# A change to a kernel

A Trainium2 kernel in raw Bass. Each change is traced through the code before it is run; then its result is given, and at the end why.

## The inputs

From the reference program:

~~~python
D_MODEL = 1024
BATCH = 1
SEQ = 256
DEPTH = 2
HEAD_DIM = 64
N_A_LAYERS = DEPTH // 2
N_B_LAYERS = DEPTH - N_A_LAYERS
MEM_LEN = 256
MEM_HEADS = 4
MEM_W = MEM_HEADS * HEAD_DIM
CONV_W = D_MODEL - MEM_W
CONV_K = 31
NSA_HEADS = (D_MODEL - MEM_W) // HEAD_DIM
NSA_W = NSA_HEADS * HEAD_DIM
NSA_KV_GROUPS = 2
HEADS_PER_GROUP = NSA_HEADS // NSA_KV_GROUPS
CMP_L = 32
CMP_STRIDE = 16
CMP_HID = 256
SEL_L = 64
N_SEL = 16
WIN = 512
Q_BLOCK = 128
D_FF = 4 * D_MODEL
KV_W = 6 * NSA_KV_GROUPS * HEAD_DIM
A_IN_W = 2 * CONV_W + MEM_W
B_IN_W = NSA_W + MEM_W + 3 * NSA_HEADS
DEPTH_2 = 1
SB_HEADS = 8
SB_HEAD_DIM = 64
MLA_HEADS = 8
QK_NOPE_DIM = 64
QK_ROPE_DIM = 32
V_HEAD_DIM = 64
Q_LORA_RANK = 256
KV_LORA_RANK = 128
SB_WIDTH = SB_HEADS * SB_HEAD_DIM
MLA_WIDTH = MLA_HEADS * V_HEAD_DIM
D_MIX = SB_WIDTH + MLA_WIDTH
IN_COLS = 3 * SB_WIDTH + Q_LORA_RANK + KV_LORA_RANK + QK_ROPE_DIM
D_FF_2 = 2816
CONV_WIDTH = 3
PLE_DIM = 256
ROPE_THETA = 10000.0
NORM_EPS = 1e-6
def setup_inputs(seed=0):
    out = dict(first_inputs(seed))
    for name, value in second_inputs(seed + 1).items():
        if name != "x":
            out[name + "_2"] = value
    return out
def setup_inputs(seed=0):
    import zlib
    import numpy as np
    out = dict(_drawn_inputs(seed))
    spreads = {}
    factors = {'mem_norm_g': 6.416,
     'mem_q_norm_g': 8.0,
     'mem_k_norm_g': 8.0,
     'a_b_glu': 8.0,
     'a_dw_b': 4.307,
     'a_ln_b': 8.0,
     'b_gate_b': 35.692,
     'b_q_norm_g': 6.946,
     'k_norm_g': 7.826,
     'cmp_pe_k': 8.0,
     'cmp_pe_v': 3.367,
     'g_q_lat_2': 8.0,
     'g_kv_lat_2': 3.636,
     'g_grp_sb_2': 12.443,
     'g_grp_mla_2': 11.003,
     'g_post_mix_2': 2.67,
     'conv_b_2': 8.0,
     'g_post_ffn_2': 2.979,
     'g_ple_gate_2': 7.978,
     'b_ple_gate_2': 64.0,
     'g_post_ple_2': 3.126}
    for name, (base, spread) in spreads.items():
        noise = np.random.default_rng([zlib.crc32(name.encode()), seed]).standard_normal(out[name].shape)
        drawn = base * np.exp(spread * noise) if base else spread * noise
        out[name] = __import__('jax').numpy.asarray(drawn.astype(out[name].dtype))
    for name, factor in factors.items():
        out[name] = (out[name] * factor).astype(out[name].dtype)
    return out
~~~

## The kernel

This version passes the check below. Parts that the changes do not touch are left out, as marked.

~~~python
import math
from contextlib import ExitStack
import numpy as np
import concourse.bass as bass
from concourse import mybir
F32 = mybir.dt.float32
F32R = mybir.dt.float32r
BF16 = mybir.dt.bfloat16
I32 = mybir.dt.int32
ALU = mybir.AluOpType
ACT = mybir.ActivationFunctionType
X_AXIS = mybir.AxisListType.X
SEQ = 256
KD = 8
TT = SEQ // 128
# ... lines 16 to 23 left out
CONV_TILES = 6
# ... lines 25 to 43 left out
    def add(name, rows, columns, width=256, first=0, column=0):
# ... lines 45 to 78 left out
WEIGHT_BLOCKS = weight_blocks()
# ... lines 80 to 100 left out
        self.branch, self.tt, self.heads, self.outs = branch, tt, heads, outs
        self.group, self.first, self.last = group, first, last
# ... lines 103 to 105 left out
        self.tt, self.members = tt, members
# ... lines 107 to 110 left out
        self.tt, self.g, self.odd, self.covered, self.skipped = tt, g, odd, covered, skipped
        self.first, self.last = odd == 0, odd == 1
# ... lines 113 to 138 left out
        for tt in range(TT):
# ... lines 140 to 143 left out
        for tt in range(TT):
# ... lines 145 to 165 left out
def psum_tiles():
    out = []
    def linear(stage, n, first=0):
        out.extend((stage, t) for t in range(first, first + n) if psum_of(stage, t) == (stage, t))
    def normed(name, stage, n):
        linear(stage, 2)
        linear(f"{name}.stat", 1)
        linear(stage, 1, 2)
        linear(f"{name}.bc", 1)
        linear(stage, n - 3, 3)
# ... lines 176 to 182 stand in the diff
                normed(name, into, sizes[0] * per)
            elif n < len(sizes):
                linear(into, sizes[n] * per, KD * n * per)
            if n >= 1:
                linear(back, KD, KD * (n - 1))
    linear("a_in", 2)
    linear("mix0.stat", 1)
    linear("mix0.bc", 1)
    linear("a_in", 4, 2)
# ... lines 192 to 291 left out
    for w in range(n + 1):
# ... lines 293 to 296 left out
        if w == 0:
            linear("sb.stat", 1)
# ... lines 299 to 301 left out
    linear("o", 8)
    linear("ple", 1)
    linear("postmix.stat", 1)
# ... lines 305 to 321 stand in the diff
        out += [u.group for u in UNITS[kind] if u.last]
    out += [("nsa", tt, g) for tt in range(TT) for g in range(2)]
# ... lines 324 to 329 left out
WEIGHT_TILES = []
for _n, (_name, _r, _, _c, _) in enumerate(WEIGHT_BLOCKS):
# ... lines 332 to 335 left out
WEIGHTS_OF = {tile: w for w, (_, _, tile) in enumerate(WEIGHT_TILES)}
# ... lines 337 to 339 left out
    for w, (_, _, (stage, t)) in enumerate(WEIGHT_TILES):
# ... lines 341 to 353 left out
def build(nc, x_in, mem_in, p_in, pos_in, consts_in, weights_in, out):
    ctx = ExitStack()
    with ctx:
        def sb(name, shape, dt=F32):
            return ctx.enter_context(nc.sbuf_tensor(name, shape, dt))
        semaphores = {}
        def sem(name):
            if name not in semaphores:
                semaphores[name] = ctx.enter_context(nc.semaphore(name.replace(".", "_")))
            return semaphores[name]
# ... lines 364 to 381 left out
        sq = sb("sq", [128, KD, SEQ])
# ... lines 383 to 405 left out
        square_sum = sb("square_sum", [128, SEQ])
        unused_roots = sb("unused_roots", [128, 16])
# ... lines 408 to 417 left out
        ident_b = sb("ident_b", [128, 128], BF16)
        cbias_b = sb("cbias_b", [128, 128], BF16)
# ... lines 420 to 434 left out
        conv = hid[:, 4096:4096 + 1536].rearrange("p (c t) -> p c t", c=CONV_TILES)
        conv2 = q[:, 2:8, :]
        diagonals = [flatten(act32)[:, 0:1024], flatten(act32)[:, 1024:2048], flatten(q)[:, 1024:2048]]
# ... lines 438 to 441 left out
        cmp_fold, folded_rows = hid[:, 4608:4640], hid[:, 4672:4736]
# ... lines 443 to 479 left out
        def const(name, a=0, n=None):
            at, width = CONST_AT[name]
            return C[:, at + a:at + (width if n is None else a + n)]
        def block_done(eng, b):
            name, r, _, c, _ = WEIGHT_BLOCKS[b]
# ... lines 485 to 498 left out
        def raw_weights(w):
            b, half, _ = WEIGHT_TILES[w]
            n = 128 * WEIGHT_BLOCKS[b][2]
            return ring[:, b % RING, n * half:n * half + n], n
        def split_high(act, w):
# ... lines 504 to 509 left out
            src, n = raw_weights(w)
            nc.scalar.activation(split_hi[:, w % SPLIT, 0:n], src, ACT.Copy).then_inc(sem("high_parts"), 1)
        def split_low(eng, engine, w):
# ... lines 513 to 515 left out
            src, n = raw_weights(w)
# ... lines 517 to 525 left out
        def wait_tile(eng, *tile):
            eng.wait_ge(sem("psum_ready"), TILE[tile] + 1)
# ... lines 528 to 541 left out
        def bcast(ap, n):
            return ap.unsqueeze(2).to_broadcast([ap.shape[0], ap.shape[1], n])
# ... lines 544 to 548 left out
        HEAD_NORMS = {"qm0": 2, "mk0": 2, "mk1": 2, "ks": 2}
        inverted = ("mix0", "mem", "qm0", "mk0", "mk1", "mlp0", "mix1", "ks", "mlp1", "smix", "qlat", "kvlat", "sb",
                    "postmix", "ffn", "postffn", "plegate", "postple")
        summed = ("mix0", "mlp0", "mix1", "mlp1", "smix", "postmix", "postffn", "postple")
# ... lines 553 to 555 left out
        def wait_summed(eng, name):
            eng.wait_ge(sem("summed"), summed.index(name) + 1)
# ... lines 558 to 560 left out
        def _(sp_):
            def load(b):
                _, _, kts, _, width = WEIGHT_BLOCKS[b]
                sp_.dma_start(ring[:, b % RING, 0:kts * width], weights_in[b, :, 0:kts * width])\
# ... lines 565 to 571 stand in the diff
                sp_.wait_ge(sem(f"conv.shifted{n}"), 16)
                for s in range(SHIFTS):
                    width = SHIFTED_COLS if s < SHIFTS - 1 else SHIFTED_COLS - SHIFTS
                    sp_.dma_start(shifted[32 * s:32 * s + 32, n, :, 0:width],
                                  conv_rows[n][:, s:s + width].rearrange("(j c) t -> c j t", j=4)).then_inc(sem(f"conv.shifted{n}"), 16)
            for b in range(NBLOCKS):
# ... lines 578 to 584 left out
                elif b >= 1:
                    sp_.wait_ge(sem("x_in" if b == 1 else "consts_in"), 16)
                load(b)
            for t in range(0, KD, 2):
                sp_.wait_ge(sem("result"), t + 2)
                sp_.dma_start(out[:, SEQ * t:SEQ * t + 2 * SEQ], flat(x[:, t:t + 2, :])).then_inc(sem("stored"), 16)
            sp_.wait_ge(sem("stored"), 16 * (KD // 2))
        @block.tensor
        def _(pe):
            def take(*tile):
                n = TILE[tile]
                if n >= NPS:
                    pe.wait_ge(sem(f"bank_emptied{n % NPS}"), n // NPS)
                return banks[n % NPS]
# ... lines 599 to 601 left out
            def mm(dst, lhsT, rhs, start=True, stop=True):
                return nc.tensor.matmul(dst, lhsT, rhs, start=start, stop=stop)
            def ready(last):
                last.then_inc(sem("psum_ready"), 1)
            def product(dst, stationary, moving, start, stop):
                for n, (i, j) in enumerate(((0, 0), (0, 1), (1, 0))):
                    last = mm(dst, stationary[i], moving[j], start and n == 0, stop and n == 2)
                return last
            def split_tile(stage, t):
                w = WEIGHTS_OF[stage, t]
                low_ready(pe, w)
                kts = WEIGHT_BLOCKS[WEIGHT_TILES[w][0]][2]
                return [part[:, w % SPLIT, 0:128 * kts].rearrange("p (k c) -> p k c", k=kts)
                        for part in (split_hi, split_lo)], kts
# ... lines 616 to 627 left out
            def linear(stage, first, count, act, arriving=None, arrivals=KD):
                for t in range(first, first + count):
                    w, kts = split_tile(stage, t)
                    dst = take(stage, t)
                    for k in range(kts):
                        if arriving is not None and t == first and k < arrivals:
                            pe.wait_ge(sem(arriving), k + 1)
                        last = product(dst[:, 0:SEQ], [part[:, k, :] for part in w], [part[:, k, :] for part in act],
                                       k == 0, k == kts - 1)
                    ready(last)
            def linear_tokens(stage, first, count, act, tokens=range(TT)):
                for t in range(first, first + count, 2):
# ... lines 640 to 646 left out
                    for tt in tokens:
                        tok = slice(128 * tt, 128 * tt + 128)
                        for k in range(kts):
                            last = product(dst[:, 256 * tt:256 * tt + 256].rearrange("p (s c) -> p s c", s=2),
                                           [part[:, k, tok] for part in act], [part[:, :, k, :] for part in w],
                                           k == 0, k == kts - 1)
                    if TT - 1 in tokens:
                        ready(last)
# ... lines 655 to 664 stand in the diff
                                  k == 0, k == nt - 1)
                ready(last)
            def folded_stat(name):
                wait_summed(pe, name)
                dst = take(f"{name}.stat", 0)
                apart = name in last_apart
                for tt in range(TT):
                    last = mm(dst[:, tt:tt + 1], square_sum[:, 128 * tt:128 * tt + 128], const("ones", 0, 1),
                              tt == 0 or not apart, not apart)
                if apart:
                    pe.wait_ge(sem(f"{name}.squares"), KD)
# ... lines 676 to 679 left out
            def arriving_squares(name, dst, k):
                pe.wait_ge(sem(f"{name}.squares"), k + 1)
                for tt in range(TT):
                    last = mm(dst[:, tt:tt + 1], sq[:, k, 128 * tt:128 * tt + 128], const("ones", 0, 1),
                              k == 0 and tt == 0, k == KD - 1 and tt == TT - 1)
                if k == KD - 1:
# ... lines 686 to 693 stand in the diff
                    last = mm(dst[:, 128 * tt:128 * tt + 128], rc[:, c:c + 1].to_broadcast([128, 128]), const("ident"))
                ready(last)
# ... lines 696 to 700 left out
            def head_stat(name, first=0):
                nt = HEAD_NORMS[name]
                pe.wait_ge(sem(f"{name}.squares"), 1)
# ... lines 704 to 709 left out
            def head_bcast(name):
                nt = HEAD_NORMS[name]
# ... lines 712 to 724 left out
                return nc.tensor.transpose(dst, src, const("ident")[0:k, 0:k])
# ... lines 726 to 770 left out
            def mem_out_transposed(kind):
                for tt in range(TT):
                    pe.wait_ge(sem(f"{kind}.o"), tt + 1)
                    dst = take(f"{kind}.oT", tt)
                    for i in range(2):
# ... lines 776 to 782 stand in the diff
                for k in range(SHIFTED_TAPS):
                    live = slice(0, 32 * min(SHIFTS, TAPS - SHIFTS * k))
# ... lines 785 to 788 left out
            def query_heads_stat(name, first, count):
                dst = take(f"{name}.stat", 0)
# ... lines 791 to 795 left out
            def group_scores(n):
# ... lines 797 to 800 left out
                for i, (g, j) in enumerate(u.members):
# ... lines 802 to 804 left out
                    last = mm(both[:, :, 128 * u.tt:128 * u.tt + 128], ident_b[:, :], rows(cbias_b[:, :], 2), False, True)
                ready(last)
            def compressed_scores():
                pe.wait_ge(sem("kcmp"), 1)
                pe.wait_ge(sem("bf16_consts"), 1)
                for t in range(2, KD):
# ... lines 811 to 816 stand in the diff
                           kcmp_parts[:, :, 16 * (h // 6):16 * (h // 6) + 16], h == 0, False)
                    ready(mm(both[:, :, 0, :], ident_b[:, :], rows(cmpbias_b[:, 16 * tt:16 * tt + 16], 12), False, True))
            def compressed_transposed():
                pe.wait_ge(sem("cmp.scaled"), 1)
                dst = take("cmp.T", 0)
                for n in range(4):
                    last = transpose(dst[0:96, 128 * n:128 * n + 128], cmpp[:, n, :])
# ... lines 824 to 831 stand in the diff
                ready(last)
            def begin_outputs(burst):
# ... lines 834 to 837 left out
            def compressed_outputs(burst):
                dst = begin_outputs(burst)
                pe.wait_ge(sem("nsa.compressed_values"), 1)
                wait_emptied(pe, "cmp.T", 0)
# ... lines 842 to 844 left out
            def group_outputs(burst, branches, unit=None):
# ... lines 846 to 851 left out
                for branch in branches:
                    for k in range(kts):
# ... lines 854 to 862 left out
                        last = product(own_dst, [part[:, k, 2 * branch + burst.g, 64 * burst.odd:64 * burst.odd + 128]
# ... lines 864 to 866 left out
                if branch == 1 and unit in (None, 2):
# ... lines 868 to 873 stand in the diff
                group_scores(0)
# ... lines 875 to 895 left out
            projected = (act_hi, act_lo)
            def chunk_of(n):
                return [part[:, n % 2, :, :] for part in (hidden_hi, hidden_lo)]
# ... lines 899 to 908 stand in the diff
                        folded_stat(name)
                        linear_halves(into, 2, 1, act)
                        full_bcast(name)
                        linear_halves(into, 3, sizes[0] * per - 3, act)
                    elif n < len(sizes) and per == 1:
                        linear_halves(into, KD * n * per, sizes[n] * per, act)
                    elif n < len(sizes):
                        linear(into, KD * n * per, sizes[n] * per, act)
                    if n >= 1:
                        pe.wait_ge(sem(signal), KD * (n - 1) + sizes[n - 1])
                        linear_halves(back, KD * (n - 1), KD, hidden_parts[:, :, (n - 1) % 2, :, :])
            def block_ready(name, r=0):
                b = BLOCK_AT[name, r, 0]
# ... lines 922 to 927 stand in the diff
            full_bcast("mix0")
            linear("a_in", 2, 4, projected)
            pe.wait_ge(sem("mem.squares"), 1)
            dst = take("mem.sums", 0)
            for k in range(KD):
                j = k % 4
                last = mm(dst[32 * j:32 * j + 32, 0:SEQ], const("ones", 0, 32), sq[:, k, :], k < 4, k >= 4)
# ... lines 935 to 970 left out
            for c in range(CONV_TILES):
                if c < OWN_CONV:
                    pe.wait_ge(sem("conv.done"), c + 1)
                else:
                    pe.wait_ge(sem("conv.shifted_done"), c - OWN_CONV + 1)
# ... lines 976 to 985 left out
            for c in range(CONV_TILES):
                pe.wait_ge(sem("ln.squares"), c + 1)
# ... lines 988 to 993 left out
            for t in range(ahead):
                w, _ = split_tile("out0", t)
# ... lines 996 to 1000 left out
            for t in range(ahead):
                w, _ = split_tile("out0", t)
# ... lines 1003 to 1016 left out
            def compress(n, half):
# ... lines 1018 to 1024 left out
                if half == 0:
                    last.then_inc(sem("compress_used"), 1)
# ... lines 1027 to 1033 stand in the diff
                    last = mm(dst[:, 32 * c:32 * c + 32], cmp_partial[:, "kv".index(n), 128 * c:128 * c + 128], cmp_fold)
                ready(last)
# ... lines 1036 to 1096 left out
            pe.wait_ge(sem("kc.squares"), 1)
# ... lines 1098 to 1115 left out
            for tt in range(TT):
                for g in range(2):
# ... lines 1118 to 1123 stand in the diff
                for t in (h - h % 2, h - h % 2 + 1):
                    wait_emptied(pe, "s_in", t)
# ... lines 1126 to 1128 left out
                mm(dst[:, 0:384], ident_b[:, :], sbias_b[:, :], True, False)
# ... lines 1130 to 1172 left out
            for t in range(7, 10):
                stick_scores(t - 3)
                linear("s_in", t, 1, projected)
# ... lines 1176 to 1178 left out
                stick_sums(h)
            linear("s_lat", 0, 1, projected)
# ... lines 1181 to 1186 stand in the diff
            wait_emptied(pe, "s_lat", 1)
            dst = take("krope.swap", 0)
            ready(mm(dst[0:96, 0:SEQ], const("swap")[64:96, :], krope[64:96, :]))
            linear_tokens("s_val", 0, 2, projected, (1,))
# ... lines 1191 to 1207 left out
            for t in (0, 2):
                wait_emptied(pe, "s_val", t)
# ... lines 1210 to 1216 left out
            for w in range(len(units) + 2):
                if w + 1 < len(units):
                    scores("mla", units[w + 1], w + 1)
# ... lines 1220 to 1226 stand in the diff
                    wait_emptied(pe, "v_up", 0)
                    wait_emptied(pe, "v_up", 1)
                if w >= 2:
                    outputs("mla", units[w - 2], w - 2)
            def output_blocks(t, first):
                w, _ = split_tile("o", t)
# ... lines 1233 to 1254 left out
            def embeddings(tiles):
                w = block_ready("ple")
                for t in tiles:
                    dst = take("ple", t)
                    for k in range(2):
                        last = mm(dst[:, 0:SEQ], w[:, k, 128 * t:128 * t + 128], pT[:, k, :], k == 0, k == 1)
                    ready(last)
            embeddings(range(1))
# ... lines 1263 to 1284 stand in the diff
        def _(act):
            own = [0]
# ... lines 1287 to 1290 left out
            def do(dst, src, func, bias=0.0, scale=1.0, **more):
                return nc.scalar.activation(dst, src, func, bias=bias, scale=scale, **more)
            def copy(dst, src, scale=1.0):
                return nc.scalar.activation(dst, src, ACT.Copy, scale=scale)
            def root(name, n, dim):
                wait_tile(act, f"{name}.stat", 0)
                c = RC[name]
                do(smalls[:, c:c + n], bank(f"{name}.stat", 0)[:, 0:n], ACT.Sqrt, const("eps6"), 1.0 / dim)\
                    .then_inc(emptied(f"{name}.stat", 0), 1)
# ... lines 1300 to 1306 left out
            def empty(tile, dst, src, func=ACT.Copy):
                wait_tile(act, *tile)
                return copy(dst, src).then_inc(emptied(*tile), 1)
            def pump(stage, t):
                split_high(act, WEIGHTS_OF[stage, t] + SPLIT)
            def high(dst, src, signal):
                copy(dst, src).then_inc(sem(signal), 1)
            def high_of_x(t, dst, gname, name):
                copy(dst[:, t, :], x[:, t, :], const(gname, t, 1)).then_inc(sem(f"{name}.high"), 1)
            def squares_of_x(stage, first, norm, dst, gname):
                for t in range(KD):
# ... lines 1318 to 1321 left out
                    do(sq[:, t, :], x[:, t, :], ACT.Square).then_inc(sem(f"{norm}.squares"), 1)
# ... lines 1323 to 1344 left out
            act.wait_ge(sem("cleared"), 1)
# ... lines 1346 to 1353 left out
            do(flat(sq[:, :, :]), flat(x[:, :, :]), ACT.Square).then_inc(sem("mix0.squares"), KD)
# ... lines 1355 to 1358 left out
            for c in range(CONV_TILES):
# ... lines 1360 to 1364 left out
                if c == 1:
                    act.wait_ge(sem("mem_in"), 16)
                    do(flat(sq[:, :, :]), flat(y[:, :, :]), ACT.Square).then_inc(sem("mem.squares"), 1)
# ... lines 1368 to 1375 left out
            wait_emptied(act, "a_in", 12)
            wait_emptied(act, "a_in", 13)
            do(flat(sq[:, 0:2, :]), flat(y[:, 0:2, :]), ACT.Square).then_inc(sem("qm0.squares"), 1)
# ... lines 1379 to 1386 left out
            def memory_key_squares(l):
                for t in range(2):
                    wait_emptied(act, f"mem_kv{l}", t)
                do(flat(sq[:, 2 + 2 * l:4 + 2 * l, :]), flat(y[:, 2 + 2 * l:4 + 2 * l, :]), ACT.Square)\
                    .then_inc(sem(f"mk{l}.squares"), 1)
# ... lines 1392 to 1408 left out
            for c in range(CONV_TILES):
                act.wait_ge(sem("ln.centered"), c + 1)
                do(sq[:, c, :], conv2[:, c, :], ACT.Square).then_inc(sem("ln.squares"), 1)
# ... lines 1412 to 1427 left out
            def mlp(l, norm, inputs, gname, following):
                squares_of_x(f"out{l}", 0, f"mlp{l}", mlp_hi, f"g_mlp{l}")
                into, back = f"mlp_in{l}", f"mlp_out{l}"
                norm_of(f"mlp{l}", into)
                for n in range(len(MLP_CHUNKS) + 1):
                    if n < len(MLP_CHUNKS):
                        for t in range(KD * n, KD * n + KD):
                            if t >= 4:
                                act.wait_ge(sem(f"mlp{l}.hidden"), t - 3)
                            wait_tile(act, into, t)
                            copy(slots2[:, t % 4, :], bank(into, t)[:, SEQ:2 * SEQ]).then_inc(sem(f"mlp{l}.second_half"), 1)
# ... lines 1439 to 1571 left out
            def group_exponentials(n):
# ... lines 1573 to 1577 left out
                for i in range(len(u.heads)):
                    c = STAT_COL["nsa", n] + i
                    part = slice(u.keys * i, u.keys * (i + 1))
                    g, j, _ = u.heads[i]
# ... lines 1582 to 1595 left out
            for w in range(len(NSA_UNITS) + 4):
# ... lines 1597 to 1605 left out
                if w == CMP_TRANSPOSED - 2:
                    act.wait_ge(sem("cmp.centered"), 1)
                    do(flat(cmpp), flat(cmpp), ACT.Exp).then_inc(sem("cmp.probs"), 1)
                if w == CMP_TRANSPOSED + 1:
                    wait_tile(act, "cmp.T", 0)
# ... lines 1611 to 1635 left out
            def stick_squares(pairs):
                for pair in pairs:
                    wait_out_emptied(act, ("sb", pair))
                    do(sq[:, pair, :], osb[:, pair, :], ACT.Square).then_inc(sem("sb.squares"), 1)
# ... lines 1640 to 1659 left out
            do(flat(sq[:, 0:2, :]), flat(lat[:, 0:2, :]), ACT.Square).then_inc(sem("qlat.squares"), 1)
# ... lines 1661 to 1663 left out
            do(sq[:, 2, :], lat[:, 2, :], ACT.Square).then_inc(sem("kvlat.squares"), 1)
# ... lines 1665 to 1692 left out
            def raw_outputs(stage, norm, gname):
                for t in range(KD):
# ... lines 1695 to 1698 left out
                    do(sq[:, t, :], ps, ACT.Square).then_inc(sem(f"{norm}.squares"), 1)
# ... lines 1700 to 1702 left out
            def squares_after(norm, after, between=None, raw=True):
                for t in range(KD):
# ... lines 1705 to 1707 left out
                    do(sq[:, t, :], x[:, t, :], ACT.Square).then_inc(sem(f"{norm}.squares"), 1)
# ... lines 1709 to 1719 left out
            for t in range(KD):
                act.wait_ge(sem("ffn.normed"), t + 1)
                high(act_hi[:, t, :], act32[:, t, :], "ffn.high")
            def first_taps(c):
                for i, col in enumerate((c, UP_PAIRS + c)):
                    wait_tile(act, "up", 2 * c + i)
                    sl = (2 * c + i) % 4
                    do(slots[:, sl, :], bank("up", 2 * c + i)[:, 0:SEQ], ACT.Identity, const("conv_b", col, 1),
                       const("conv_w", 3 * col + 2, 1))\
                        .then_inc(sem("ffn.first_taps"), 1)
            def gelu(c):
                act.wait_ge(sem("ffn.gate"), c + 1)
                do(product_of(c), slots[:, (2 * c) % 4, :], ACT.Gelu_apprx_tanh).then_inc(sem("ffn.gelu"), 1)
            def high_hidden(c):
                act.wait_ge(sem("ffn.product"), c + 1)
                high(hidden_hi[:, (c // KD) % 2, c % KD, :], product_of(c), "ffn.high_hidden")
            for n in range(len(UP_CHUNKS) + 1):
# ... lines 1737 to 1745 left out
                if n >= 1:
                    for t in range(KD * (n - 1), KD * n):
                        if n == len(UP_CHUNKS):
# ... lines 1749 to 1753 left out
                            do(sq[:, t % KD, :], y[:, t % KD, :], ACT.Square).then_inc(sem("postffn.squares"), 1)
# ... lines 1755 to 1762 left out
            for t in range(KD + 1):
                if t < KD:
                    wait_emptied(act, "ple_gate", t)
                    do(slots2[:, t % 4, :], slots[:, t % 4, :], ACT.Sigmoid, const("b_plegate", t, 1))\
                        .then_inc(sem("ple.sigmoid"), 1)
                    if t >= 2:
                        pump("ple_gate", t)
                if t >= 1:
                    act.wait_ge(sem("ple.gated"), t)
                    do(sq[:, t - 1, :], y[:, t - 1, :], ACT.Square).then_inc(sem("postple.squares"), 1)
                    if t < KD:
                        copy(y[:, t - 1, :], y[:, t - 1, :], const("g_postple", t - 1, 1)).then_inc(sem("scaled_outputs"), 1)
            root("postple", 2, 1024)
            copy(y[:, KD - 1, :], y[:, KD - 1, :], const("g_postple", KD - 1, 1)).then_inc(sem("scaled_outputs"), 1)
        @block.gpsimd
        def _(pool):
# ... lines 1779 to 1784 stand in the diff
                while done[0] < min(upto, NTILES):
                    split_low(pool, "gpsimd", done[0])
# ... lines 1787 to 1805 stand in the diff
            nc.gpsimd.tensor_copy(sbias_b[:, :], const("sbias")).then_inc(sem("bf16_consts"), 1)
            low_parts(WEIGHTS_OF["out0", 1] + 1)
            for c in range(CONV_TILES):
                pool.wait_ge(sem("mixed0.value"), c + 1)
                nc.gpsimd.tensor_copy(act_hi[:, c, :], mix[:, c, :]).then_inc(sem("mixed0.high"), 1)
            low_parts(WEIGHTS_OF["kv", 5] + 1)
# ... lines 1812 to 1825 stand in the diff
            own = [0]
            def step(ins):
# ... lines 1828 to 1833 left out
            def tt_(dst, a, b, op):
                return nc.vector.tensor_tensor(dst, a, b, op)
# ... lines 1836 to 1842 left out
            def invert(name, n):
                wait_emptied(dve, f"{name}.stat", 0)
# ... lines 1845 to 1848 left out
            def scaled(tile, dst, src, factor):
                wait_tile(dve, *tile)
                tt_(dst, src, factor, ALU.mult).then_inc(emptied(*tile), 1)
            def pump(stage, t):
                split_low(dve, "vector", WEIGHTS_OF[stage, t] + SPLIT)
            def low(dst_, src, high_, signal):
                tt_(dst_, src, high_.bitcast(F32), ALU.subtract).then_inc(sem(signal), 1)
# ... lines 1856 to 1863 left out
            def fold(name, t):
                if name in last_apart and t == KD - 1:
                    return
                dve.wait_ge(sem(f"{name}.squares"), t + 1)
                if t == 0:
                    return
                if t >= 2:
                    dve.wait_ge(sem("square_sum"), folded[0])
                ins = tt_(square_sum[:, :], square_sum[:, :] if t >= 2 else sq[:, 0, :], sq[:, t, :], ALU.add)
                if t == KD - 1 - (name in last_apart):
                    assert summed[sums[0]] == name
                    sums[0] += 1
                    ins.then_inc(sem("summed"), 1)
                else:
                    ins.then_inc(sem("square_sum"), 1)
# ... lines 1879 to 1904 left out
                wait_tile(dve, kind, "S", n)
# ... lines 1906 to 1923 left out
            def finish_plain(kind, group):
                us = inverse_sums(kind, group)
                wait_out(dve, group)
                _, _, tt, _ = group
# ... lines 1928 to 1954 left out
            def taps(n):
                for _ in range(n):
# ... lines 1957 to 1961 left out
                    if j == TAPS:
                        dve.wait_ge(sem("vector_step"), max(sum_step))
                        tt_(conv[:, c, :], conv[:, c, :], sums[1], ALU.add).then_inc(sem("conv.done"), 1)
# ... lines 1965 to 1969 left out
                    elif j == 1:
                        if c:
                            dve.wait_ge(sem("conv.done"), c)
# ... lines 1973 to 1987 left out
                low(flat(hidden_lo[:, 1, part, :]), flat(y[:, part, :]), flat(hidden_hi[:, 1, part, :]), "mem.act")
# ... lines 1989 to 1995 stand in the diff
                if c == 3:
# ... lines 1997 to 2005 left out
                wait_tile(dve, "a_in", 2 * c + 1)
                tt_(half[:, 256:512], bank("a_in", 2 * c + 1)[:, 0:SEQ], rb[:, :], ALU.mult).then_inc(sem("glu.gate"), 1)
# ... lines 2008 to 2014 left out
                wait_emptied(dve, "a_in", 2 * c)
# ... lines 2016 to 2027 left out
            def shifted_sum(n):
                c = OWN_CONV + n
                wait_tile(dve, "conv.sum", n)
                ts(conv[:, c, :], bank("conv.sum", n)[:, 0:SEQ], const("dw_b", c, 1), ALU.add).then_inc(sem("conv.shifted_done"), 1)
                dve.wait_ge(sem("conv.shifted_done"), n + 1)
                dve.sem_inc(emptied("conv.sum", n), 1)
# ... lines 2034 to 2055 left out
            dve.wait_ge(sem("conv.done"), OWN_CONV)
            dve.wait_ge(sem("conv.shifted_done"), CONV_TILES - OWN_CONV)
# ... lines 2058 to 2109 left out
            def mlp(l, *after):
                angles = rope_angles() if l == 1 else iter(())
                residual(f"out{l}", 0, mlp_hi, mlp_lo, f"g_mlp{l}", f"mlp{l}")
                into, back = f"mlp_in{l}", f"mlp_out{l}"
# ... lines 2114 to 2118 left out
                for n in range(len(MLP_CHUNKS) + 1):
                    if n < len(MLP_CHUNKS):
                        for t in range(KD * n, KD * n + KD):
                            wait_tile(dve, into, t)
                            dve.wait_ge(sem(f"mlp{l}.second_half"), t + 1)
                            tt_(slots[:, t % 4, :], bank(into, t)[:, 0:SEQ], slots2[:, t % 4, :], ALU.add).then_inc(emptied(into, t), 1)
                            wait_emptied(dve, into, t)
# ... lines 2126 to 2156 left out
            def compress_windows(a, n):
                wait_emptied(dve, "kv", a)
                for g in range(2):
                    src = tkv[64 * g:64 * g + 64, a, :].rearrange("p (n s) -> p s n", s=16)
# ... lines 2161 to 2208 left out
            def query_factors(name, first, width, stride):
                c = RC[name] + first
                view = slice(c, c + TT * stride)
                src, dst = (part[:, view].rearrange("p (t h) -> p t h", t=TT)[:, :, 0:width] for part in (smalls, rc))
# ... lines 2213 to 2402 left out
                nc.vector.tensor_copy(osb[:, pair, :], obank(("sb", pair))[:, 0:SEQ]).then_inc(out_emptied(("sb", pair)), 1)
# ... lines 2404 to 2512 left out
            for tt in range(TT):
                wait_tile(dve, "mla.oT", tt)
                tt_(mix[:, 4:8, 128 * tt:128 * tt + 128], bank("mla.oT", tt)[:, :].rearrange("p (a t) -> p a t", a=4),
                    bcast(const("g_mla"), 128), ALU.mult).then_inc(emptied("mla.oT", tt), 1)
# ... lines 2517 to 2519 left out
            def post_norm(name, after=None, raw=True):
# ... lines 2521 to 2537 left out
                if after is not None:
# ... lines 2539 to 2549 stand in the diff
                low(act_lo[:, t, :], act32[:, t, :], act_hi[:, t, :], "ffn.act")
            wait_tile(dve, "ffn.bc", 0)
            for t in range(KD):
                stt(act32[:, t, :], x[:, t, :], const("g_ffn", t, 1), bank("ffn.bc", 0)[:, 0:SEQ], ALU.mult, ALU.mult)\
                    .then_inc(sem("ffn.normed"), 1)
                if t >= 1:
                    low_of_normed(t - 1)
            dve.wait_ge(sem("ffn.normed"), KD)
            dve.sem_inc(emptied("ffn.bc", 0), 1)
            low_of_normed(KD - 1)
            def hidden_product(c):
                wait_emptied(dve, "up", 2 * c + 1)
                dve.wait_ge(sem("ffn.gelu"), c + 1)
                tt_(product_of(c), product_of(c), slots[:, (2 * c + 1) % 4, :], ALU.mult)\
                    .then_inc(sem("ffn.product"), 1)
            def low_hidden(c):
                n = (c // KD) % 2
                dve.wait_ge(sem("ffn.high_hidden"), c + 1)
                low(hidden_lo[:, n, c % KD, :], product_of(c), hidden_hi[:, n, c % KD, :], "ffn.hidden")
            def release(c):
                dve.wait_ge(sem("ffn.hidden"), c + 1)
                dve.sem_inc(emptied("up", 2 * c), 1)
            def taps(c):
                for k in (1, 0):
                    if k == 0 and c % KD:
                        low_hidden(c - 1)
                    for i, col in enumerate((c, UP_PAIRS + c)):
                        sl = (2 * c + i) % 4
                        if k == 1:
                            dve.wait_ge(sem("ffn.first_taps"), 2 * c + i + 1)
# ... lines 2580 to 2584 left out
                        if k == 0:
                            ins.then_inc(emptied("up", 2 * c + 1) if i else sem("ffn.gate"), 1)
# ... lines 2587 to 2624 left out
            for t in range(KD):
                wait_emptied(dve, "ple", t)
            for t in range(KD + 1):
# ... lines 2628 to 2631 left out
                if t >= 1:
                    dve.wait_ge(sem("ple.sigmoid"), t)
                    tt_(y[:, t - 1, :], slots2[:, (t - 1) % 4, :], q[:, t - 1, :], ALU.mult).then_inc(sem("ple.gated"), 1)
# ... lines 2635 to 2650 left out
    part = [kv[:, 128 * n:128 * n + 128] for n in range(6)]
# ... lines 2652 to 2764 left out
~~~

## The check

Each version is built for the chip and then run in the instruction-level simulator with its race detector on. The run must end, and the outputs must be finite and agree with the reference within bounds. A version can fail by a data race, a semaphore race, a deadlock, NaN or inf, wrong values, a read of memory that it has not written, or a refusal by the build. The simulator fills memory that was never written with NaN and refuses most reads of bytes that still belong to an earlier tile.

## Change 1, to the kernel above

~~~diff
--- before.py
+++ after.py
@@ -176,7 +176,6 @@
     def mlp(name, into, back, sizes, per):
         for n in range(len(sizes) + 1):
             if n == 0 and per == 2:
-                linear(f"{name}.stat", 1)
                 linear(f"{name}.bc", 1)
                 linear(into, sizes[0] * per)
             elif n == 0:
@@ -305,17 +304,20 @@
     linear("ple", 2, 1)
     linear("postmix.bc", 1)
     linear("ple", 5, 3)
+    linear("ffn.stat", 1)
     mlp("ffn", "up", "down", UP_CHUNKS, 2)
     linear("postffn.stat", 1)
     linear("postffn.bc", 1)
+    linear("ple_gate", 1)
     linear("plegate.stat", 1)
-    linear("ple_gate", 3)
+    linear("ple_gate", 2, 1)
     linear("plegate.bc", 1)
     linear("ple_gate", 5, 3)
     linear("postple.stat", 1)
     linear("postple.bc", 1)
     return out
 TILE = {name: n for n, name in enumerate(psum_tiles())}
+FILLERS_BEFORE = {"ffn": 3, "postffn": 4, "postple": 3}
 def output_groups():
     out = []
     for kind in ("mem0", "mem1"):
@@ -565,7 +567,7 @@
                    .then_inc(sem(f"weights_in{b % RING}"), 16)
             def store_rows(n):
                 c = OWN_CONV + n
-                sp_.wait_ge(sem("cleared"), 2)
+                sp_.wait_ge(sem("cleared"), 4)
                 sp_.wait_ge(sem("glu.ready"), c + 1)
                 sp_.dma_start(conv_rows[n], glu[:, c, :]).then_inc(sem(f"conv.shifted{n}"), 16)
             def load_shifted(n):
@@ -655,10 +657,11 @@
             def keep_busy(dst, n):
                 for _ in range(n):
                     mm(dst[:, :], ident_b[:, :], rows(cbias_b[:, :], 4))
-            def full_stat(name, nt, src=None, signal=None):
+            def full_stat(name, nt, src=None, signal=None, fillers=0):
                 src = sq if src is None else src
+                dst = take(f"{name}.stat", 0)
+                keep_busy(dst, fillers)
                 pe.wait_ge(sem(f"{name}.squares"), nt if signal is None else signal)
-                dst = take(f"{name}.stat", 0)
                 for tt in range(TT):
                     for k in range(nt):
                         last = mm(dst[:, tt:tt + 1], src[:, k, 128 * tt:128 * tt + 128], const("ones", 0, 1),
@@ -686,8 +689,7 @@
                     ready(last)
             def full_bcast(name):
                 dst = take(f"{name}.bc", 0)
-                if name in ("ffn", "postffn"):
-                    keep_busy(dst, 4)
+                keep_busy(dst, FILLERS_BEFORE.get(name, 0))
                 wait_inverted(pe, name)
                 for tt in range(TT):
                     c = RC[name] + tt
@@ -776,7 +778,7 @@
                         last = transpose(dst[:, 128 * i:128 * i + 128], otok[:, tt, 128 * i:128 * i + 128])
                     ready(last)
             def shifted_taps(n):
-                pe.wait_ge(sem("conv.diagonals"), 2 + n + 1)
+                pe.wait_ge(sem("pool_step"), 2 + n + 1)
                 pe.wait_ge(sem(f"conv.shifted{n}"), 16 * (1 + SHIFTS))
                 dst = take("conv.sum", n)
                 blocks = diagonals[n].rearrange("p (j k c) -> p j k c", j=4, k=SHIFTED_TAPS)
@@ -811,6 +813,7 @@
                     wait_emptied(pe, "b_in", t)
                 for tt in range(TT):
                     dst = take("cmp.S", tt)
+                    keep_busy(dst, 3)
                     both = dst[:, 0:384].rearrange("p (h b n) -> p h b n", h=12, b=2)
                     for h in range(12):
                         mm(both[:, h, :, :], query_stack[:, h, 128 * tt:128 * tt + 128],
@@ -824,8 +827,8 @@
                 ready(last)
             def group_transposed(n):
                 dst = take("nsa", "T", n)
-                if n < 4:
-                    keep_busy(dst, 8 if n == 0 else 3)
+                if n < 5:
+                    keep_busy(dst, (14, 3, 3, 3, 8)[n])
                 pe.wait_ge(sem("nsa.scaled"), n + 1)
                 for i in range(4):
                     last = transpose(dst[:, 128 * i:128 * i + 128], probs[:, n % 3, 128 * i:128 * i + 128])
@@ -868,6 +871,7 @@
                     last.then_inc(sem("nsa.outputs"), 1)
             def group_attention():
                 n = len(NSA_UNITS)
+                keep_busy(take("qb.stat", 0), 4)
                 pe.wait_ge(sem("nsa.keys"), 4)
                 pe.wait_ge(sem("nsa.queries"), 6)
                 query_heads_stat("qb", 5, 3)
@@ -899,10 +903,8 @@
             def mlp(name, into, back, signal, sizes, per, act):
                 for n in range(len(sizes) + 1):
                     if n == 0 and per == 2:
-                        dst = take(f"{name}.stat", 0)
-                        for k in range(KD):
-                            arriving_squares(name, dst, k)
                         full_bcast(name)
+                        keep_busy(take(into, 0), 8)
                         linear(into, 0, sizes[0] * per, act, f"{name}.act")
                     elif n == 0:
                         linear_halves(into, 0, 2, act, f"{name}.act")
@@ -922,6 +924,8 @@
                 pe.wait_ge(sem(f"weights_in{b % RING}"), 16 * (b // RING + 1))
                 _, _, kts, _, width = WEIGHT_BLOCKS[b]
                 return ring[:, b % RING, 0:kts * width].rearrange("p (k c) -> p k c", k=kts)
+            pe.wait_ge(sem("cleared"), 3)
+            keep_busy(take("a_in", 0), 36)
             pe.wait_ge(sem("consts_in"), 16)
             linear("a_in", 0, 2, projected, "mix0.act")
             folded_stat("mix0")
@@ -1027,7 +1031,7 @@
                 else:
                     ready(last)
             def compress_sum(n):
-                pe.wait_ge(sem("cmp.folds"), 2)
+                pe.wait_ge(sem("pool_step"), 7)
                 wait_emptied(pe, f"cmp_{n}", 0)
                 dst = take(f"cmp_{n}.sum", 0)
                 for c in range(2):
@@ -1118,6 +1122,7 @@
                     wait_out_emptied(pe, ("nsa", tt, g))
             for tt in range(TT):
                 wait_out_emptied(pe, ("mem1", "mem", tt, 0))
+            keep_busy(take("out1", 0), 5)
             linear_halves("out1", 0, KD, act_parts)
             mlp_block(1)
             def stick_scores(h):
@@ -1181,6 +1186,7 @@
             full_stat("qlat", 2, signal=1)
             linear("s_lat", 1, 1, projected)
             full_stat("kvlat", 1, src=sq[:, 2:3, :], signal=1)
+            keep_busy(take("s_val", 0), 8)
             linear_tokens("s_val", 0, 2, projected, (0,))
             full_bcast("qlat")
             full_bcast("kvlat")
@@ -1220,7 +1226,7 @@
                 if 1 <= w <= len(units):
                     probs_transposed("mla", units[w - 1], w - 1)
                 if w == 0:
-                    full_stat("sb", 4)
+                    full_stat("sb", 4, fillers=3)
                 if w == 3:
                     full_bcast("sb")
                 if w == 2:
@@ -1263,22 +1269,31 @@
             folded_stat("postmix")
             embeddings(range(1, 3))
             full_bcast("postmix")
-            embeddings(range(3, KD))
+            embeddings(range(3, 6))
+            dst = take("ffn.stat", 0)
+            for k in range(2):
+                arriving_squares("ffn", dst, k)
+            embeddings(range(6, 7))
+            for k in range(2, 5):
+                arriving_squares("ffn", dst, k)
+            embeddings(range(7, KD))
+            for k in range(5, KD):
+                arriving_squares("ffn", dst, k)
             mlp("ffn", "up", "down", "ffn.hidden", UP_CHUNKS, 2, projected)
             keep_busy(take("postffn.stat", 0), 10)
             folded_stat("postffn")
             full_bcast("postffn")
-            w, _ = split_tile("ple_gate", 0)
-            stat, dst = take("plegate.stat", 0), take("ple_gate", 0)
-            for k in range(KD):
-                arriving_squares("plegate", stat, k)
-                pe.wait_ge(sem("plegate.act"), k + 1)
-                last = product(dst[:, 0:SEQ], [part[:, k, :] for part in w], [part[:, k, :] for part in projected],
-                               k == 0, k == KD - 1)
+            keep_busy(take("ple_gate", 0), 12)
+            linear("ple_gate", 0, 1, projected, "plegate.act")
+            pe.wait_ge(sem("plegate.summed"), KD - 1)
+            dst = take("plegate.stat", 0)
+            for tt in range(TT):
+                last = mm(dst[:, tt:tt + 1], square_sum[:, 128 * tt:128 * tt + 128], const("ones", 0, 1))
             ready(last)
             linear("ple_gate", 1, 2, projected)
             full_bcast("plegate")
             linear("ple_gate", 3, KD - 3, projected)
+            keep_busy(take("postple.stat", 0), 10)
             folded_stat("postple")
             full_bcast("postple")
         @block.scalar
@@ -1779,6 +1794,8 @@
             def tt_(dst, a, b, op):
                 return nc.gpsimd.tensor_tensor(dst, a, b, op)
             nc.gpsimd.memset(unused_roots[:, :], 0.0).then_inc(sem("cleared"), 1)
+            nc.gpsimd.memset(ident_b[:, :], 0.0).then_inc(sem("cleared"), 1)
+            nc.gpsimd.memset(cbias_b[:, :], 0.0).then_inc(sem("cleared"), 1)
             nc.gpsimd.memset(glu[:, :, 0:PAD], 0.0).then_inc(sem("cleared"), 1)
             done = [0]
             def low_parts(upto):
@@ -1787,19 +1804,20 @@
                     done[0] += 1
             pool.wait_ge(sem("more_consts_in"), 16)
             folded_ident, stacked_ident = (flatten(tmp)[:, 512 * i:512 * i + 64 // (i + 1)] for i in range(2))
-            tt_(folded_ident, const("ident", 0, 64), const("ident", 64, 64), ALU.add).then_inc(sem("conv.diagonals"), 1)
-            pool.wait_ge(sem("conv.diagonals"), 1)
-            tt_(stacked_ident, folded_ident[:, 0:32], folded_ident[:, 32:64], ALU.add).then_inc(sem("conv.diagonals"), 1)
-            pool.wait_ge(sem("conv.diagonals"), 2)
+            tt_(folded_ident, const("ident", 0, 64), const("ident", 64, 64), ALU.add).then_inc(sem("pool_step"), 1)
+            pool.wait_ge(sem("pool_step"), 1)
+            tt_(stacked_ident, folded_ident[:, 0:32], folded_ident[:, 32:64], ALU.add).then_inc(sem("pool_step"), 1)
+            pool.wait_ge(sem("pool_step"), 2)
             def conv_diagonals(n):
                 tt_(diagonals[n].rearrange("p (b c) -> p b c", c=32), rows(stacked_ident, 32),
-                    bcast(const("dw_shifted", 32 * n, 32), 32), ALU.mult).then_inc(sem("conv.diagonals"), 1)
+                    bcast(const("dw_shifted", 32 * n, 32), 32), ALU.mult).then_inc(sem("pool_step"), 1)
             wait_inverted(pool, "mix0")
             conv_diagonals(0)
             low_parts(2 * SPLIT)
             conv_diagonals(1)
             low_parts(3 * SPLIT)
             conv_diagonals(2)
+            pool.wait_ge(sem("cleared"), 3)
             nc.gpsimd.tensor_copy(ident_b[:, :], const("ident"))
             nc.gpsimd.tensor_copy(cbias_b[:, :], const("cbias"))
             nc.gpsimd.tensor_copy(cmpbias_b[:, :], const("cmpbias"))
@@ -1812,14 +1830,22 @@
             wait_tile(pool, "kv", 0)
             nc.gpsimd.memset(tkv[:, :, 256:272], 0.0).then_inc(sem("tkv.padded"), 1)
             wait_tile(pool, "kv", 4)
-            tt_(folded_rows, const("ident", 0, 64), const("ident", 64, 64), ALU.add).then_inc(sem("cmp.folds"), 1)
-            pool.wait_ge(sem("cmp.folds"), 1)
-            tt_(cmp_fold, folded_rows[:, 0:32], folded_rows[:, 32:64], ALU.add).then_inc(sem("cmp.folds"), 1)
+            tt_(folded_rows, const("ident", 0, 64), const("ident", 64, 64), ALU.add).then_inc(sem("pool_step"), 1)
+            pool.wait_ge(sem("pool_step"), 6)
+            tt_(cmp_fold, folded_rows[:, 0:32], folded_rows[:, 32:64], ALU.add).then_inc(sem("pool_step"), 1)
             low_parts(WEIGHTS_OF["s_val", 3] + 1)
             pool.wait_ge(sem("krope.rotated"), 1)
             pool.wait_ge(sem("low_gpsimd"), LOW_ENGINE[:done[0]].count("gpsimd"))
             nc.gpsimd.tensor_copy(kcat[64:96, :, :], rows(tmp[64:96, 1, 256:512], 8)).then_inc(sem("kcat"), 1)
             pool.wait_ge(sem("kcat"), 1)
+            low_parts(WEIGHTS_OF["ple_gate", 2] + 1)
+            wait_tile(pool, "postffn.stat", 0)
+            for t in range(1, KD):
+                pool.wait_ge(sem("plegate.squares"), t + 1)
+                if t >= 2:
+                    pool.wait_ge(sem("plegate.summed"), t - 1)
+                tt_(square_sum[:, :], square_sum[:, :] if t >= 2 else sq[:, 0, :], sq[:, t, :], ALU.add)\
+                    .then_inc(sem("plegate.summed"), 1)
             low_parts(NTILES)
         @block.vector
         def _(dve):
@@ -1989,7 +2015,7 @@
             def gate_released(c):
                 dve.wait_ge(sem("glu.ready"), c + 1)
                 dve.sem_inc(emptied("a_in", 2 * c + 1), 1)
-            dve.wait_ge(sem("cleared"), 2)
+            dve.wait_ge(sem("cleared"), 4)
             for c in range(CONV_TILES):
                 half = tmp2[:, c % 2, :]
                 scaled(("a_in", 2 * c), half[:, 0:256], bank("a_in", 2 * c)[:, 0:SEQ], rb[:, :])
@@ -2539,11 +2565,13 @@
                     lows(KD - 2)
             for t in range(KD):
                 fold("postmix", t)
-                pump("o", t)
+                if t < KD - 1:
+                    pump("o", t)
             invert("postmix", 2)
             for t in range(KD):
                 wait_emptied(dve, "o", t)
             post_norm("postmix", "ffn", raw=False)
+            pump("o", KD - 1)
             invert("ffn", 2)
             def low_of_normed(t):
                 dve.wait_ge(sem("ffn.high"), t + 1)
~~~

### Trace

1. The hunks in order.
 - psum_tiles: `ffn.stat` moves out of `mlp` to after `ple` 3..7. `ple_gate` 0 now precedes `plegate.stat`.
 - `FILLERS_BEFORE` is new.
 - SP and DVE wait for `cleared` 4 instead of 2.
 - `full_stat` takes its bank before the squares wait and gains fillers. `full_bcast` uses the dictionary.
 - `conv.diagonals` and `cmp.folds` merge into `pool_step`.
 - Fillers are added or raised at `cmp.S`, `nsa T`, `qb.stat`, `up` 0, `a_in` 0, `out1` 0, `s_val` 0, `sb.stat`, `ple_gate` 0, `postple.stat`, `postple.bc`.
 - PE interleaves `ffn` squares with embeddings. `plegate.stat` comes from `square_sum`.
 - Pool clears `ident_b` and `cbias_b`, and sums the plegate squares.
 - DVE delays `pump("o", KD - 1)`.

2. `cleared`. Pool issues four memsets: `unused_roots` 1, `ident_b` 2, `cbias_b` 3, `glu` 4. ACT waits 1, PE waits 3, SP and DVE wait 4. Does each value name the intended write? One engine makes all increments, and the Trainium skill's PSUM page gives the GpSimd queue as strict FIFO. The third increment therefore covers `cbias_b`, and 4 covers the `glu` pad that SP and DVE need. The raised 4 replaces the old 2 exactly.

3. First fillers. `keep_busy(take("a_in", 0), 36)` multiplies zeroed `ident_b` by `rows(cbias_b, 4)`: 512 columns, one bank of 2 KiB. Tile 0 needs no bank wait. Later Pool does `tensor_copy(ident_b...)`: can it overwrite while PE still reads? Before it stands `wait_inverted(pool, "mix0")`; that inversion follows `mix0.stat`, which PE makes after the fillers. The tensor-engine page says matmuls complete in program order, so the reads are finished. Pool's own write-after-write is held by `pool.wait_ge(sem("cleared"), 3)`. Closed on both sides.

4. Fillers generally. `mm` defaults to start and stop. They leave `has_written` set on 512 columns and finite data. Every real product after them begins with a starting matmul, which clears the whole bank's bits, and readers use only columns then written. For `a_in` 0, `up` 0, `out1` 0, `s_val` 0 and `ple_gate` 0, the following `linear` call takes the same tile again; the wait is on the same value, so it repeats harmlessly. After the start, `ident_b` holds identity and the fillers read nothing that is still being written: `compressed_scores` waits `bf16_consts` before `cmp.S`, and, `qb.stat` apart, which likely stands behind an earlier wait in the lines left out, all the other added ones come later on PE.

5. `keep_busy(take("qb.stat", 0), 4)` precedes `query_heads_stat("qb", 5, 3)`. Could an earlier call have put `b_in` tiles 0..4 in the same PSUM tile, which fillers would wipe? Tiles 5, 6, 7 of `b_in` are the last NSA tile and the two memory tiles. The earlier call and its name are left out. No printed line shows a second user of `qb.stat`, so this stays as a risk, not a finding.

6. `nsa T`: tuple (14, 3, 3, 3, 8) is indexed for n = 0..4 under `n < 5`. Index 4 is the last and is in range.

7. `pool_step`. Increments: `folded_ident` 1, `stacked_ident` 2, diagonals 3, 4, 5, `folded_rows` 6, `cmp_fold` 7. `shifted_taps(n)` waits 3 + n, so 3, 4, 5. Pool waits 6 before reading `folded_rows`; PE waits 7 before `cmp_fold`. All exact. Whether an omitted line still names an old semaphore cannot be seen.

8. `ffn.stat` order. psum order: `ple` 3..7, `ffn.stat`, `ffn.bc`, `up`. PE becomes ready with `ple` 3, 4, 5, then 6, 7; `ready` for `ffn.stat` comes only at k = 7, after embeddings(7). The `psum_ready` count therefore matches TILE. The open group stays in its own bank, so `ple` 6 and 7 clear none of its bits. Squares are consumed k = 0..1, 2..4, 5..7, with start only at k = 0, tt = 0.

9. Could step 8 deadlock? `ple` 6 now waits for `ffn.squares` 2, and `ple` 7 for 5. A cycle would need ACT or DVE to demand `ple` 6 before the second square or `ple` 7 before the fifth. The lines of `squares_after` that may empty `ple` are left out. An emptying of `ple` t at trip t would ask for tile 6 after six squares, which is consistent. The printed DVE wait on all `ple` tiles is much later, at the gate. No cycle is shown.

10. `pump("o", KD - 1)` on DVE moves behind `post_norm`. It makes the low part of weight o7 + SPLIT, which PE wants only for an `up` tile, after `full_bcast("ffn")`. That needs `invert("ffn", 2)`, which follows the pump on DVE. `post_norm` needs `postmix.bc` and ACT, not that low part. The order of DVE's low parts is kept in the printed lines, and no cycle appears.

11. plegate sum. Pool, after `wait_tile(pool, "postffn.stat", 0)`, runs t = 1..7. At t = 1 it waits squares 2 and writes `sq0 + sq1`. At t = 2 it waits squares 3 and summed 1. At t = 7 it waits squares 8 and summed 6, and increments to 7. PE waits `KD - 1` = 7. The values are exact, and each waits on its predecessor's completion, which also answers the GPSIMD page's warning about consecutive Pool instructions. Operands are SBUF, legal for Pool.

12. Other users of `square_sum`. DVE's postffn sum and PE's read of it both end before `postffn.stat` is ready, so Pool's first write is ordered. The next writer is DVE's `fold("postple", 1)`, which needs `postple.squares`; these need `ple.gated`, the sigmoids, gate tiles and `plegate.bc`, hence the inverted stat PE made from `square_sum`. The same chain protects `sq` from ACT's postple squares while Pool reads.

13. The two stat matmuls both use start: the second clears bits, not the data of column 0, so both columns survive. Ready order is `ple_gate` 0, `plegate.stat`, `ple_gate` 1, 2, as `linear("ple_gate", 2, 1)` lists it (n = 2, first = 1).

14. Can Pool reach the sum? `low_parts(WEIGHTS_OF["ple_gate", 2] + 1)` stands before it. PE forms `ple_gate` 0 from `plegate.act` without the sum, so slots free up to that tile. Low parts for tiles 3 onward come after the sum, and PE needs them only after `plegate.bc`. ACT's printed pumps start at t = 2 in the last loop; the earlier ones are left out. No printed cycle.

15. `full_stat`'s earlier take merely exchanges two waits that both had to pass. `sb` with three fillers has its bank before the squares.

16. The riskiest new access is Pool's write of `square_sum`, closed by `wait_tile(pool, "postffn.stat", 0)` before and the wait on `plegate.summed` after. Remaining doubt is in unseen lines: the earlier use of `qb.stat`, and who empties `ple`. The forecast is that the version passes.

Verdict before the run: it passes the check (chance of passing: 75 in 100).

### Result

The version passed the check. It also gave the right result on a Trainium2 chip.

## Why change 1 passed

A near version failed with a data race:

~~~text
RaceCondition: Single-core race (core 0)
READ(unused_roots) without proper synchronization with prior op WRITE(unused_roots) which is Pool instruction #7, but this READ is only synchronized with Pool instructions through #5.
Prior Instruction I-10266 :  PL Memset out=[dt.float32@unused_roots_set:[[16, 128], [1, 16]]] mode=Const constant=0  update:S[cleared]++1
Current Instruction I-8059 : ACT Activation wait:S[cleared]>=1 out=[dt.float32@unused_roots_set+15:[[16, 128], [1, 1]]] in=[dt.float32@unused_roots_set+14:[[16, 128], [1, 1]], 0, 1, 0] func=ActivationFunctionType.Sqrt 
~~~

From that version to this one:

~~~diff
--- before.py
+++ after.py
@@ -304,7 +304,6 @@
     linear("ple", 2, 1)
     linear("postmix.bc", 1)
-    linear("ple", 3, 3)
+    linear("ple", 5, 3)
     linear("ffn.stat", 1)
-    linear("ple", 2, 6)
     mlp("ffn", "up", "down", UP_CHUNKS, 2)
     linear("postffn.stat", 1)
@@ -926,5 +925,5 @@
                 _, _, kts, _, width = WEIGHT_BLOCKS[b]
                 return ring[:, b % RING, 0:kts * width].rearrange("p (k c) -> p k c", k=kts)
-            pe.wait_ge(sem("cleared"), 2)
+            pe.wait_ge(sem("cleared"), 3)
             keep_busy(take("a_in", 0), 36)
             pe.wait_ge(sem("consts_in"), 16)
@@ -1795,7 +1794,7 @@
             def tt_(dst, a, b, op):
                 return nc.gpsimd.tensor_tensor(dst, a, b, op)
+            nc.gpsimd.memset(unused_roots[:, :], 0.0).then_inc(sem("cleared"), 1)
             nc.gpsimd.memset(ident_b[:, :], 0.0).then_inc(sem("cleared"), 1)
             nc.gpsimd.memset(cbias_b[:, :], 0.0).then_inc(sem("cleared"), 1)
-            nc.gpsimd.memset(unused_roots[:, :], 0.0).then_inc(sem("cleared"), 1)
             nc.gpsimd.memset(glu[:, :, 0:PAD], 0.0).then_inc(sem("cleared"), 1)
             done = [0]
@@ -1819,5 +1818,5 @@
             low_parts(3 * SPLIT)
             conv_diagonals(2)
-            pool.wait_ge(sem("cleared"), 2)
+            pool.wait_ge(sem("cleared"), 3)
             nc.gpsimd.tensor_copy(ident_b[:, :], const("ident"))
             nc.gpsimd.tensor_copy(cbias_b[:, :], const("cbias"))
@@ -2017,5 +2016,5 @@
                 dve.wait_ge(sem("glu.ready"), c + 1)
                 dve.sem_inc(emptied("a_in", 2 * c + 1), 1)
-            dve.wait_ge(sem("cleared"), 2)
+            dve.wait_ge(sem("cleared"), 4)
             for c in range(CONV_TILES):
                 half = tmp2[:, c % 2, :]
~~~

The easiest break was `cleared`, one counter now carrying four Pool memsets and waited on at different values. The new order is `unused_roots` 1, `ident_b` 2, `cbias_b` 3, `glu` pad 4. ACT still has `act.wait_ge(sem("cleared"), 1)`, so `unused_roots` must come first. PE's filler wait and Pool's overwrite wait are 3, and SP and DVE wait 4.

The near version put `unused_roots` third. The message names the pair: the Memset of `unused_roots`, Pool instruction #7, and an ACT Sqrt with `wait:S[cleared]>=1`, synchronized only through #5, likely the `ident_b` memset, which made that first increment. The rule, from code and message: a threshold covers only the writes up to the increment that reaches it. In the parent kernel `unused_roots` also came first.

In the near version DVE's wait of 2 covered no `glu` write either. PE's and Pool's waits of 2 did cover `ident_b` and `cbias_b` in that order; they became 3 because one memset moved ahead.

The near `psum_tiles` listed `ffn.stat` before `ple` 6 and 7, while the PE code makes it ready after them, so a wait for `ffn.stat` could be met by `ple` 6. That effect was not run. This version lists `linear("ple", 5, 3)` first.

The trace in hindsight. Step 2 decided it: it pairs each value of `cleared` with its write, including ACT's 1. Step 8 closes the other near-version fault by counting ready order; both numberings recount correctly, as do steps 7, 11 and 13.

Step 5 guesses that `b_in` 5, 6, 7 are "the last NSA tile and the two memory tiles"; `for t in range(2, KD)` in `compressed_scores`, with `nsa.queries` 6, likely makes them all query tiles. Step 4's "all the other added ones come later on PE" sets `qb.stat` apart, whose cover rests on unprinted lines. Steps 9, 12 and 14 lean on left-out emptying and pump lines. The passing run settles the `qb.stat` and `ple` doubts for this version; the chip result was right too.

To carry over. When increments are added to a shared counter semaphore, list them in program order and check every existing wait, the unedited ones too, against the write that reaches its value. When a PSUM tile moves in the allocation list, compare its place with the order in which PE signals ready.
